# A change to a kernel

A Trainium2 kernel in raw Bass. Each change is traced through the code before it is run; then its result is given, and at the end why.

## The inputs

From the reference program:

~~~python
D_MODEL = 1024
BATCH = 1
SEQ = 1024
DEPTH = 2
DEC_BATCH = 8
DEC_SEQ = 4
PAST_LEN = 1024
PAGE_SIZE = 128
N_EVEN = (DEPTH + 1) // 2
N_ODD = DEPTH // 2
A_HEADS = 4
A_HEAD_DIM = D_MODEL // 8
A_WIDTH = A_HEADS * A_HEAD_DIM
A_CHUNK = 128
B_HEADS = 4
B_HEAD_DIM = D_MODEL // 8
B_WIDTH = B_HEADS * B_HEAD_DIM
B_CHUNK = 64
C_HEADS = 16
C_HEAD_DIM = D_MODEL // C_HEADS
C_WIDTH = C_HEADS * C_HEAD_DIM
C_QBLOCK = 128
C_BIAS_INIT = -7.0
FFN_HIDDEN = -(-8 * D_MODEL // (3 * 256)) * 256
DN_ALPHA = (2 * DEPTH) ** 0.25
DN_BETA = (8 * DEPTH) ** -0.25
LN_EPS = 1e-5
RMS_EPS = 1e-6
AB_SPLITS = [A_WIDTH, 2 * A_WIDTH, 2 * A_WIDTH + B_WIDTH, 2 * A_WIDTH + 2 * B_WIDTH, 2 * A_WIDTH + 3 * B_WIDTH]
AB_IN = 2 * A_WIDTH + 4 * B_WIDTH
kernel_name = 'hybrid_gmlp_hgrn2_stickbreak_step'
_drawn_inputs = setup_inputs
def setup_inputs(seed: int = 0) -> dict:
    key = jax.random.key(seed)
    ks = jax.random.split(key, 24)
    f32 = jnp.float32
    n = lambda i, shape: jax.random.normal(ks[i], shape, f32)
    n_pages = PAST_LEN // PAGE_SIZE
    n_pool = (DEC_BATCH * n_pages * 5) // 4
    page_table = jax.random.permutation(ks[5], n_pool)[:DEC_BATCH * n_pages].reshape(DEC_BATCH, n_pages).astype(jnp.int32)
    return {
        'x_prompt': n(0, (BATCH, SEQ, D_MODEL)),
        'x_sample': n(1, (DEC_BATCH, DEC_SEQ, D_MODEL)),
        'state_b': n(2, (N_EVEN, DEC_BATCH, B_HEADS, B_HEAD_DIM, B_HEAD_DIM)),
        'cache_k': n(3, (N_ODD, n_pool, PAGE_SIZE, C_HEADS, C_HEAD_DIM)),
        'cache_v': n(4, (N_ODD, n_pool, PAGE_SIZE, C_HEADS, C_HEAD_DIM)),
        'page_table': page_table,
        'ab_w_in': n(6, (N_EVEN, D_MODEL, AB_IN)) * D_MODEL ** -0.5,
        'ab_w_out': n(7, (N_EVEN, A_WIDTH + B_WIDTH, D_MODEL)) * ((A_WIDTH + B_WIDTH) ** -0.5 * DN_BETA),
        'a_w_s': n(8, (N_EVEN, A_HEADS, A_CHUNK, A_CHUNK)) * A_CHUNK ** -0.5,
        'a_b_s': 1.0 + 0.1 * n(9, (N_EVEN, A_HEADS, A_CHUNK)),
        'a_ln_g': 1.0 + 0.1 * n(10, (N_EVEN, A_WIDTH)),
        'a_ln_b': 0.1 * n(11, (N_EVEN, A_WIDTH)),
        'b_lb_logits': 0.5 * n(12, (DEPTH + 1, B_WIDTH)),
        'b_norm_g': 1.0 + 0.1 * n(13, (N_EVEN, B_HEAD_DIM)),
        'c_w_in': n(14, (N_ODD, D_MODEL, 3 * C_WIDTH)) * D_MODEL ** -0.5,
        'c_w_out': n(15, (N_ODD, C_WIDTH, D_MODEL)) * (C_WIDTH ** -0.5 * DN_BETA),
        'c_logit_bias': C_BIAS_INIT + 0.3 * n(23, (N_ODD, C_HEADS)),
        'ln1_g': 1.0 + 0.1 * n(16, (DEPTH, D_MODEL)),
        'ln1_b': 0.1 * n(17, (DEPTH, D_MODEL)),
        'ln2_g': 1.0 + 0.1 * n(18, (DEPTH, D_MODEL)),
        'ln2_b': 0.1 * n(19, (DEPTH, D_MODEL)),
        'ffn_w_gate': n(20, (DEPTH, D_MODEL, FFN_HIDDEN)) * D_MODEL ** -0.5,
        'ffn_w_up': n(21, (DEPTH, D_MODEL, FFN_HIDDEN)) * D_MODEL ** -0.5,
        'ffn_w_down': n(22, (DEPTH, FFN_HIDDEN, D_MODEL)) * (FFN_HIDDEN ** -0.5 * DN_BETA),
    }
def setup_inputs(seed=0):
    import zlib
    import numpy as np
    out = dict(_drawn_inputs(seed))
    spreads = {}
    factors = {'cache_k': 4.111, 'cache_v': 3.335, 'a_b_s': 2.845, 'b_norm_g': 3.702, 'c_logit_bias': 8.0}
    for name, (base, spread) in spreads.items():
        noise = np.random.default_rng([zlib.crc32(name.encode()), seed]).standard_normal(out[name].shape)
        drawn = base * np.exp(spread * noise) if base else spread * noise
        out[name] = jnp.asarray(drawn.astype(out[name].dtype))
    for name, factor in factors.items():
        out[name] = (out[name] * factor).astype(out[name].dtype)
    return out
~~~

## The kernel

This version passes the check below. Parts that the changes do not touch are left out, as marked.

~~~python
from contextlib import ExitStack
import concourse.bass as bass
from concourse import mybir
F32 = mybir.dt.float32
F32R = mybir.dt.float32r
I32 = mybir.dt.int32
ALU = mybir.AluOpType
ACT = mybir.ActivationFunctionType
AX = mybir.AxisListType.X
P = 128
D = 1024
KD = D // P
# ... lines 13 to 15 left out
NS = DEC * DQ
T = SEQ + NS
# ... lines 18 to 25 left out
NPAIR = 8
# ... lines 27 to 33 left out
AB_TILES = 6 * HB
TB = {"ab": 0, "about": AB_TILES}
_n = AB_TILES + KD
for _l in range(LAYERS):
    if _l == 1:
        TB["c"] = _n
        _n += 3 * NPAIR
        TB["cout"] = _n
        _n += KD
    for _g, (_b, _k) in enumerate(GROUPS):
        TB["up", _l, _g] = _n
        _n += 2 * _k
        TB["down", _l, _g] = _n
        _n += KD
N_TILES = _n
SLOT_LOADS = {_s: (_t // 2, _t // 2) for _s, _t in TB.items()}
PER_PAIR = 30
NSEG = NPAIR * PER_PAIR
SEQ_KEYS = []
for _i in ("new0", 7, 6, "new1", 5, "old0", 4, 3, 2, "old1", 1, 0):
    if _i in ("new0", "new1"):
        SEQ_KEYS += [(_k, int(_i[3]), 0) for _k in "AB"]
    elif _i in ("old0", "old1"):
# ... lines 57 to 59 left out
assert len(SEQ_KEYS) == PER_PAIR
def seg_of(G):
    return (G // PER_PAIR,) + SEQ_KEYS[G % PER_PAIR]
# ... lines 63 to 78 left out
def seg_at(hp, kind, b, i):
    return PER_PAIR * hp + SEQ_KEYS.index((kind, b, i))
QUADS = (("B", 0, 0), ("B", 1, 0), ("C", 0, 0), ("C", 1, 0))
KINDS = ("q", "k", "v")
# ... lines 83 to 89 stand in the diff
TAIL_BANK = (6, 7, 0)
HEAD = ((0, 0), (1, 0), (0, 1), (0, 2), (1, 1), (1, 2))
FIRST_BANKS = (0, 1, 2, 3, 4, 5, 2, 3, 6)
FIRST_PRODUCTS = (("q", 0), ("k", 0), ("q", 1), ("k", 1), ("q", 2), ("k", 2), ("v", 2), ("v", 1), ("v", 0))
# ... lines 94 to 98 left out
def piece_at(s):
    if s not in PIECE_SLOTS:
        return None
# ... lines 102 to 108 stand in the diff
def turns_at(hp, s):
    if s not in TURN_SLOTS:
        return []
    what, later, n = TURN_SLOTS[s]
    if hp + later >= NPAIR:
        return []
    return [(what, hp + later, n)]
TURN_LIST = [("page", 0, _n) for _n in range(4)] + [("vtok", 0, _n) for _n in (2, 1)]
for _hp in range(NPAIR):
    for _s in range(PER_PAIR):
        TURN_LIST += turns_at(_hp, _s)
TURN_NO = {_x: _n for _n, _x in enumerate(TURN_LIST)}
def hybrid_step(nc, x_prompt, x_sample, state_b, cache_k, cache_v, page_table, ab_w_in, ab_w_out, a_w_s, a_b_s,
# ... lines 122 to 125 left out
    with ctx:
        def sem(name):
            return ctx.enter_context(nc.semaphore(name))
# ... lines 129 to 132 left out
        R = place(ctx, "R", [P, KD, T])
        RAW = [place(ctx, f"RAW{s}", [P, KD, P]) for s in range(2)]
        WH = [place(ctx, f"WH{s}", [P, KD, P], F32R) for s in range(2)]
        WL = [place(ctx, f"WL{s}", [P, KD, P], F32R) for s in range(2)]
        ident = place(ctx, "ident", [P, P])
# ... lines 138 to 141 left out
        biasS = place(ctx, "biasS", [P, NPAIR])
        pt = place(ctx, "pt", [1, DEC * PAGES], I32)
        zero = place(ctx, "zero", [P, 1])
# ... lines 145 to 188 left out
        with ExitStack() as s:
            E = [place(s, f"E{i}", [P, 512]) for i in range(3)]
            L = [place(s, f"L{i}", [P, 512]) for i in range(3)]
# ... lines 192 to 199 left out
            PV = [place(s, f"PV{i}", [P, 4, P]) for i in range(4)]
            QF = place(s, "QF", [P, T])
            KF = place(s, "KF", [P, T])
# ... lines 203 to 209 stand in the diff
            HL = place(s, "HL", [P, KD, T], F32R)
            SG = [place(s, f"SG{i}", [P, CW]) for i in range(3)]
            HF = [place(s, f"HF{i}", [P, CW]) for i in range(3)]
# ... lines 213 to 230 left out
        banks = [ctx.enter_context(nc.psum_tensor(f"bank{i}", [P, 512], F32)) for i in range(8)]
        w_raw = [sem(f"w_raw{s}") for s in range(2)]
        w_split = sem("w_split")
# ... lines 234 to 296 left out
        q_hi = sem("q_hi")
        k_hi = sem("k_hi")
        q_rest = sem("q_rest")
# ... lines 300 to 309 left out
        zc = sem("zc")
# ... lines 311 to 315 left out
        w_ready = sem("w_ready")
        wt_tr = sem("wt_tr")
# ... lines 318 to 369 left out
        cv_v = cache_v[0].rearrange("g p h d -> g p (h d)")
        N_POOL = cache_k.shape[1]
        ckp_v, cvp_v = (a[0, 0].rearrange("(n p) h d -> p n (h d)", p=P) for a in (ck_prompt, cv_prompt))
# ... lines 373 to 380 stand in the diff
        def rows_of(n):
            return P if n < NP else NS
        def turned_result(n, b):
# ... lines 384 to 388 left out
        VBANK = (6, 7)
# ... lines 390 to 410 left out
        XP = flat(R)[:, 0:NP * D].rearrange("p (n d) -> p n d", n=NP)
        @block.sync
        def _(sp):
            def first_weight(j):
                sp.dma_start(RAW[j][:], w_ab[:, AB_COLS[j]]).then_inc(w_raw[j], 16)
# ... lines 416 to 442 left out
            def stream(stage, pairs, kb, k0, cols, first=0, pages=None):
                with sp.Fori(first, pairs) as j:
                    for s in range(2):
                        w, col = cols(j, s)
                        col = sp.snap(col)
                        sp.wait_ge(w_split, 2 * TB[stage] + 4 * j + 2 * s + 1)
                        sp.dma_start(RAW[s][:, 0:kb, :], w[:, bass.ds(col, 1), k0:k0 + kb]
                                     .rearrange("p n k c -> p (n k) c")).then_inc(w_raw[s], 16)
                    if pages is not None:
                        copy_pages(sp.snap(pages[1] * j + pages[0]), pages[1])
# ... lines 453 to 461 stand in the diff
                    return view[first:first + 4, :, P * hp:P * hp + P].rearrange("g p c -> p g c")
                def key_pages(hp, n):
                    q = 16 * hp + n
                    if hp >= NPAIR:
                        return
                    if q >= 2:
                        sp.wait_ge(turn_mm, TURN_NO["page", (q - 2) // 16, (q - 2) % 16] + 1)
# ... lines 469 to 506 left out
                for hp in range(NPAIR):
                    cols = slice(P * hp, P * hp + P)
                    sp.wait_ge(turn_ev, TURN_NO["vtok", hp, 0] + 1)
                    sp.dma_start(cvp_v[:, :, cols], VTOK[:, 0:NP, :]).then_inc(v_store, 16)
                    sp.dma_start(cvs_v[:, cols], VTOK[P - NS:P, NP, :]).then_inc(v_store, 16)
                    key_store(hp, 2)
                    key_pages(hp, 6)
                    value_pages(hp, 1)
                    for n in (7, 8, 9):
# ... lines 516 to 521 stand in the diff
                    key_store(hp, 0)
                    value_pages(hp, 2)
# ... lines 524 to 540 stand in the diff
                sp.dma_start(RAW[j % 2][:], w_ab[:, AB_COLS[j]]).then_inc(w_raw[j % 2], 16)
            with sp.Fori(1, HB) as h:
                for j, first in enumerate(AB_COLS):
                    col = sp.snap(h + first)
                    sp.wait_ge(w_split, 12 * h + 2 * j + 1)
                    sp.dma_start(RAW[j % 2][:], w_ab[:, bass.ds(col, 1)].rearrange("p n k c -> p (n k) c"))\
                      .then_inc(w_raw[j % 2], 16)
            for l in range(LAYERS):
                if l == 0:
# ... lines 550 to 556 stand in the diff
                        sp.wait_ge(pt_load, 16)
                    stream(("up", l, g), k, KD, 0, lambda j, s: ((w_gate[l], w_up[l])[s], j + b0),
                           pages=(2 * b0, 2) if l == 0 else None)
                    if (l, g) == (LAYERS - 1, 2):
                        sp.wait_ge(d_mm, 3 * (TB["down", l, g - 1] + KD) + 4)
                        sp.dma_start(gainY[:], ln2_g[l:l + 1, :].to_broadcast([P, D])).then_inc(y_load, 16)
                        sp.dma_start(biasY[:], ln2_b[l:l + 1, :].to_broadcast([P, D])).then_inc(y_load, 16)
# ... lines 564 to 572 left out
            sp.wait_ge(k_store, 96 * NPAIR)
            sp.wait_ge(v_store, 32 * NPAIR)
        @block.gpsimd
        def _(pool):
            nc.gpsimd.memset(zero[:], 0.0).then_inc(set_pool, 1)
            nc.gpsimd.memset(ident[:], 0.0).then_inc(set_pool, 1)
# ... lines 579 to 583 left out
            nc.gpsimd.affine_select(out=ident[:], in_=ident[:], compare_op=ALU.not_equal, fill=1.0, base=0,
# ... lines 585 to 604 left out
            def split(slot, kb, loads, before, used):
                pool.wait_ge(w_raw[slot], 16 * loads)
                pool.wait_ge(d_mm, 3 * used + 1)
                nc.gpsimd.tensor_tensor(WH[slot][:, 0:kb, :], RAW[slot][:, 0:kb, :],
                                        zero[:].to_broadcast([P, kb, P]), ALU.add).then_inc(w_split, 1)
                pool.wait_ge(w_split, before + 4)
                nc.gpsimd.tensor_tensor(WL[slot][:, 0:kb, :], RAW[slot][:, 0:kb, :],
                                        WH[slot][:, 0:kb, :].bitcast(F32), ALU.subtract).then_inc(w_split, 1)
# ... lines 613 to 636 left out
            def split_pair(stage, kb, j):
                n = TB[stage]
# ... lines 639 to 649 left out
            def attention_pool():
                pool.wait_ge(ln_norm, 24 * 2)
                nc.gpsimd.memset(QDZ[:], 0.0).then_inc(at_pool, 1)
                n0 = TB["c"]
                def split_part(hp, j, part):
                    m, k = n0 + 3 * hp + j, slice(part, part + 1)
                    s = m % 2
# ... lines 657 to 666 stand in the diff
                    else:
                        rest.then_inc(w_rest, 1)
                def place_queries(hp):
                    pool.wait_ge(at_pool, 1)
                    pool.wait_ge(p_ev, unit_of(hp, "q", 2) + 1)
                    if hp:
                        pool.wait_ge(z_mm, seg_at(hp - 1, "C", 1, 0) + 1)
                        pool.wait_ge(w_ready, PER_PAIR * (hp - 1) + 24 + 3)
                    for h in range(2):
                        r = slice(64 * h, 64 * h + 64)
                        nc.gpsimd.tensor_copy(QDZ[r, :, 4 * h:4 * h + 4],
                                              QF[r, SEQ:T].rearrange("p (n i) -> p n i", i=DQ)).then_inc(qd_ready, 1)
                    pool.wait_ge(qd_ready, 2 * hp + 2)
                for part in range(8):
                    split_part(0, 2, part)
# ... lines 682 to 684 left out
                pool.wait_ge(w_split, 2 * (n0 + 2) + 4)
                for part in range(8):
                    split_part(1, 0, part)
                for at in range(-2, NSEG):
                    G = at + 2
# ... lines 690 to 697 stand in the diff
                    if s == 24 and hp < NPAIR - 1:
# ... lines 699 to 706 stand in the diff
                if l == 0:
                    splits("about", 1, KD)
                    pool.wait_ge(d_mm, 3 * TB["about"] + 8)
                    splits("about", KD // 2, KD, 1)
                else:
                    attention_pool()
                    pool.wait_ge(d_mm, 3 * TB["cout"] + 8)
                    splits("cout", KD // 2, KD, 1)
                for g, (_, k) in enumerate(GROUPS):
                    if g == 0:
                        pool.wait_ge(d_mm, 3 * TB["up", l, 0] + 9)
# ... lines 718 to 724 left out
        def _(act):
# ... lines 726 to 778 left out
            def mixed_hi(c, half):
                nc.scalar.activation(HH[:, HALVES[half], CH[c]], R[:, HALVES[half], CH[c]], ACT.Copy).then_inc(m_hi, 1)
# ... lines 781 to 852 left out
            def attention_act():
                nc.scalar.preload_act_table_set("natural_log_exp_and_others")
                n0 = TB["c"]
                def take_product(hp, kind, c, bank):
                    u = unit_of(hp, kind, c)
                    act.wait_ge(d_mm, 3 * n0 + u + 5)
                    if kind == "q":
                        if hp:
                            act.wait_ge(q_rest, 3 * hp)
                            act.wait_ge(qd_ready, 2 * hp)
                        nc.scalar.activation(QF[:, CH[c]], bank[:, 0:CW], ACT.Copy, scale=0.125).then_inc(p_ev, 1)
                        return
                    if hp:
# ... lines 866 to 869 left out
                        else:
                            act.wait_ge(turn_mm, TURN_NO["vtok", hp - 1, 0] + 1)
                            act.wait_ge(k_store, 96 * hp)
                    nc.scalar.activation((KF if kind == "k" else VF)[:, CH[c]], bank[:, 0:CW], ACT.Copy).then_inc(p_ev, 1)
                def stack(hp, kind, c):
# ... lines 875 to 887 left out
                    for h in range(2):
                        r = slice(64 * h, 64 * h + 64)
                        last = nc.scalar.activation(QS[h][r, pc], QF[r, pc], ACT.Copy)
                    last.then_inc(q_hi, 1)
                def tokens_turned(what, hp, n):
                    turn = TURN_NO[what, hp, n]
                    act.wait_ge(turn_mm, turn + 1)
                    src = banks[7][:, 0:3 * P]
                    if what == "ktok":
                        if n == 0:
                            act.wait_ge(k_store, 96 * hp + 64)
                        nc.scalar.activation(KTOK[n % 2].rearrange("p n c -> p (n c)"), src, ACT.Copy).then_inc(turn_ev, 1)
# ... lines 900 to 904 left out
                            act.wait_ge(pv_mm, seg_at(hp - 1, "D", 1, 4) + 1)
                        act.wait_ge(v_store, 32 * hp)
                    nc.scalar.activation(VTOK[:, 3 * n:3 * n + 3, :].rearrange("p n c -> p (n c)"), src,
# ... lines 908 to 914 stand in the diff
                        act.wait_ge(w_ready, G - 2)
                    act.wait_ge(e_exp, G + 1)
                    nc.scalar.activation(l, e, ACT.Ln, bias=1.0).then_inc(e_ln, 1)
                def decayed(G):
                    w = keys_of(seg_of(G)[1], seg_of(G)[3])[1]
                    l = L[G % 3][:, 0:w]
                    act.wait_ge(s_ready, G + 1)
                    nc.scalar.activation(l, l, ACT.Exp, scale=-1.0).then_inc(decay, 1)
                def turned(G):
                    w = keys_of(seg_of(G)[1], seg_of(G)[3])[1]
                    act.wait_ge(wt_tr, G + 1)
# ... lines 926 to 928 left out
                def output(G):
# ... lines 930 to 934 left out
                    if kind == "F":
                        nc.scalar.activation(R[:, hp, P * i:P * i + P], O[n % 2], ACT.Copy).then_inc(po_ev[n % 2], 1)
# ... lines 937 to 940 left out
                def sample_output(hp, g):
                    turn = TURN_NO["out", hp, g]
                    act.wait_ge(turn_mm, turn + 1)
                    for h in range(2):
                        r = slice(64 * h, 64 * h + 64)
                        last = nc.scalar.activation(R[r, hp, SEQ + 16 * g:SEQ + 16 * g + 16].rearrange("p (j i) -> p j i", i=DQ),
# ... lines 947 to 958 left out
                tokens_turned("vtok", 0, 2)
                decayed(1)
                take_product(0, "v", 0, banks[FIRST_BANKS[8]])
                tokens_turned("vtok", 0, 1)
                for at in range(NSEG + 2):
                    if at + 2 < NSEG:
                        decayed(at + 2)
                    if 1 <= at <= NSEG:
                        hb, sb = divmod(at - 1, PER_PAIR)
                        piece = piece_at(sb)
                        if hb < NPAIR - 1 and piece and piece[2] == PIECES - 1:
# ... lines 970 to 972 left out
                    if at < NSEG:
                        turned(at)
                    if 1 <= at <= NSEG:
                        hb, sb = divmod(at - 1, PER_PAIR)
                        if hb < NPAIR - 1:
                            if sb in STACK_SLOTS:
                                stack(hb + 1, *STACK_SLOTS[sb])
                        for what, hp, n in turns_at(hb, sb):
                            if what in ("ktok", "vtok"):
# ... lines 982 to 988 left out
                act.wait_ge(k_store, 96 * NPAIR)
                act.wait_ge(v_store, 32 * NPAIR)
                for b in range(2):
                    act.wait_ge(po_ev[b], NPAIR * OUTPUTS // 2)
# ... lines 993 to 995 left out
            def norm_act(n, stage, first=None):
                l, o = n // 2, 2 * (n % 2)
                def square(c):
                    for i, k in enumerate(HALVES):
                        act.wait_ge(ln_cent, 6 * n + 2 * c + i + 1)
                        nc.scalar.activation(SQ[c][:, k, :], R[:, k, CH[c]], ACT.Square).then_inc(ln_sq, 1)
                def round_weights(i):
                    act.wait_ge(w_raw[i], 16 * (SLOT_LOADS[first][i] + 1))
                    act.wait_ge(d_mm, 3 * TB[stage] + 3 * KD - 2 + i + 5)
                    nc.scalar.activation(WH[i][:], RAW[i][:], ACT.Copy).then_inc(w_first, 1)
# ... lines 1006 to 1008 left out
                def affine(c):
                    for k in range(KD):
                        act.wait_ge(ln_norm, 24 * n + 8 * c + k + 1)
                        nc.scalar.activation(XH[:, k, CH[c]], R[:, k, CH[c]], ACT.Identity, bias=lnp[:, o + 1, l, k:k + 1]).then_inc(ln_aff, 1)
# ... lines 1013 to 1024 left out
            for l in range(LAYERS):
# ... lines 1026 to 1028 left out
                for g, (_, kg) in enumerate(GROUPS):
                    done = ffn_pairs[l, g]
                    if g:
                        act.wait_ge(d_mm, 3 * (TB["down", l, g - 1] + KD) + 4)
# ... lines 1033 to 1061 left out
        def _(dve):
# ... lines 1063 to 1085 left out
            v.tensor_copy(identR[:], ident[:]).then_inc(set_dve, 1)
# ... lines 1087 to 1095 left out
            v.tensor_tensor(lbw[:, 4:16].rearrange("p (r h) -> p r h", r=3), lbp[:, 0:12].rearrange("p (r h) -> p r h", r=3),
                            lbw[:, None, 0:4].to_broadcast([P, 3, 4]), ALU.subtract).then_inc(lb_max, 2)
# ... lines 1098 to 1103 left out
            v.tensor_copy(bsS[:], bsrow[:, :, None, 0:DQ].to_broadcast([1, HB, DEC, DQ])).then_inc(par_ev, 1)
# ... lines 1105 to 1115 left out
            v.tensor_tensor(lbw[:, 24:28], lbw[:, 4:8], lbw[:, 20:24], ALU.mult).then_inc(lb_own, 1)
            dve.wait_ge(lb_own, 4)
            v.tensor_scalar(lbw[:, 28:32], lbw[:, 24:28], -1.0, 1.0, ALU.mult, ALU.add).then_inc(lb_own, 1)
# ... lines 1119 to 1124 left out
            v.tensor_scalar(selv[:, 1:2], selv[:, 0:1], -1.0, 1.0, ALU.mult, ALU.add).then_inc(cap_dve, 1)
            v.tensor_scalar(oddb, cbias[:, 1:16:2], selv[:, 0:1], None, ALU.mult).then_inc(cap_dve, 1)
            dve.wait_ge(cap_dve, 5)
            v.scalar_tensor_tensor(out=biasS[:], in0=cbias[:, 0:16:2], scalar=selv[:, 1:2], in1=oddb,
                                   op0=ALU.mult, op1=ALU.add).then_inc(cap_dve, 3)
# ... lines 1130 to 1145 left out
            def decayed(h, i):
# ... lines 1147 to 1151 left out
                v.tensor_tensor(e[:, :, 1, :], e[:, :, 1, :], q[:, :, 1, :], ALU.mult).then_inc(x_ready, 1)
# ... lines 1153 to 1181 left out
            def front_dve(h):
                dve.wait_ge(d_ev, 18 * h + 9)
                v.tensor_scalar(K[:], K[:], lbw[:, bass.ds(h + 28, 1)], None, ALU.mult).then_inc(k_ready, 1)
                dve.wait_ge(f_ready, h + 1)
                v.tensor_tensor_scan(G[:], resets[:], G[:], 0.0, ALU.mult, ALU.add).then_inc(g_ready, 1)
# ... lines 1187 to 1194 left out
            def normed(h, c):
# ... lines 1196 to 1199 left out
                v.scalar_tensor_tensor(out=o, in0=o, scalar=lbp[:, 12:13], in1=STDB[:, CH[c]], op0=ALU.mult,
                                       op1=ALU.mult).then_inc(o_own, 1)
# ... lines 1202 to 1208 left out
            def levels_dve(h, before):
# ... lines 1210 to 1226 left out
                v.tensor_tensor(EX[1][:], EX[1][:], Q[:], ALU.mult).then_inc(x_ready, 1)
                dve.wait_ge(exp_ready, 11 * h + 9)
                v.tensor_tensor(EX[0][:], EX[0][:], K[:], ALU.mult).then_inc(x_ready, 1)
                take(h, 7)
            def tail_dve(h, nxt):
                turned(h, kt_tr, KT, kt_ready)
                def spread_values():
                    v.tensor_tensor(VX, VB[0:NS, NP:NP + 1, :].to_broadcast([NS, DEC, P]),
                                    sel[:, :, None].to_broadcast([NS, DEC, P]), ALU.mult).then_inc(vx_ready, 1)
                def sample_states(first_bank):
                    dve.wait_ge(o_mm, h + 2)
                    dve.wait_ge(exp_ready, 11 * h + 11)
                    v.tensor_tensor(S0[:], S0[:], DG[:, 1, :, None].to_broadcast([P, DEC, P]), ALU.mult).then_inc(sst_own, 1)
# ... lines 1240 to 1247 left out
                for t in range(NP + 1):
                    rows = P if t < NP else NS
                    dve.wait_ge(v_tr, 3 * h + min(t // 4, 2) + 1)
                    src = banks[VBANK[t // 4]][0:rows, (t % 4) * P:(t % 4) * P + P] if t < NP else banks[5][0:NS, 0:P]
                    v.bn_stats(bst[0:rows, t, :], src).then_inc(v_own, 1)
# ... lines 1253 to 1261 left out
                for t in range(1, NP):
                    dve.wait_ge(st_chain, 8 * h + t)
                    v.scalar_tensor_tensor(out=SS[:, t, :], in0=SS[:, t - 1, :], scalar=DG[:, 0, t:t + 1],
                                           in1=banks[3 + t // 4][:, (t % 4) * P:(t % 4) * P + P],
                                           op0=ALU.mult, op1=ALU.add).then_inc(st_chain, 1)
# ... lines 1267 to 1269 left out
                for t in range(NP + 1):
                    rows = P if t < NP else NS
                    src = banks[VBANK[t // 4]][0:rows, (t % 4) * P:(t % 4) * P + P] if t < NP else banks[5][0:NS, 0:P]
                    v.tensor_scalar(VT[0:rows, t, :], src, bmv[0:rows, t, 0:1], brs[0:rows, t:t + 1],
                                    ALU.subtract, ALU.mult).then_inc(v_own, 1)
                dve.wait_ge(v_own, 21 * h + 19)
                for part, (r, a, b) in enumerate(((P, 0, NP), (NS, NP, NP + 1))):
                    x = VT[0:r, a:b, :]
                    v.tensor_tensor(x, x, gainA[0:r, bass.ds(h, 1), :].to_broadcast([r, b - a, P]), ALU.mult).then_inc(v_own, 1)
                for part, (r, a, b) in enumerate(((P, 0, NP), (NS, NP, NP + 1))):
                    dve.wait_ge(v_own, 21 * h + 20 + part)
                    x = VT[0:r, a:b, :]
                    v.tensor_tensor(x, x, biasA[0:r, bass.ds(h, 1), :].to_broadcast([r, b - a, P]), ALU.add).then_inc(vt_ready, 1)
# ... lines 1283 to 1288 left out
                for b, c, o in ((6, slice(0, 512), 0), (7, slice(512, SEQ), 0), (5, slice(SEQ, T), 256)):
                    n = c.stop - c.start
                    last = v.tensor_tensor(R[:, bass.ds(h, 1), c].rearrange("p k t -> p (k t)"), U[:, c],
                                           banks[b][:, o:o + n], ALU.mult)
# ... lines 1293 to 1304 left out
            def mixed_lo(c, half, count):
                k = HALVES[half]
                dve.wait_ge(m_hi, count)
                v.tensor_tensor(HL[:, k, CH[c]], R[:, k, CH[c]], HH[:, k, CH[c]].bitcast(F32), ALU.subtract).then_inc(m_lo, 1)
# ... lines 1309 to 1318 left out
            def attention_dve():
                def stack_rest(hp, kind, c):
# ... lines 1321 to 1325 left out
                    for h in range(2):
                        a, b = slice(64 * h, 64 * h + 64), slice(64 - 64 * h, 128 - 64 * h)
                        if kind == "q":
                            last = v.tensor_tensor(QS[h][b, pc], QF[a, pc], QS[h][a, pc].bitcast(F32), ALU.subtract)
                        else:
                            last = v.tensor_tensor(KS[1][h][a, pc], KF[a, pc], KS[0][h][a, pc].bitcast(F32), ALU.subtract)
                    if kind == "q":
                        last.then_inc(q_rest, 1)
                    else:
                        last.then_inc(k_rest, 1)
                def pages_turned(hp, n):
                    turn = TURN_NO["page", hp, n]
                    dve.wait_ge(turn_mm, turn + 1)
                    if hp or n >= 4:
                        before = (hp, *QUADS[n // 4 - 1]) if n >= 4 else (hp - 1, *QUADS[3])
                        dve.wait_ge(z_mm, seg_at(*before) + 1)
                    v.tensor_copy(KTP[n % 4][:], banks[7][:]).then_inc(turn_ev, 1)
# ... lines 1343 to 1354 stand in the diff
                    else:
                        bias = biasS[:, hp:hp + 1] if kind in "BC" else cbias[:, 2 * hp + b:2 * hp + b + 1]
                        v.tensor_scalar(e, z, bias, ZCAP, ALU.add, ALU.min).then_inc(zc, 1)
                def suffix(G):
                    hp, kind, b, i = seg_of(G)
                    w = keys_of(kind, i)[1]
                    l = L[G % 3][:, 0:w][:, ::-1]
# ... lines 1362 to 1366 left out
                    if more:
                        dve.wait_ge(s_scan, sum(seg_of(x)[1] in "ABD" for x in range(G + 1)))
                        v.tensor_copy(carry, L[G % 3][:, 0:1]).then_inc(s_ready, 1)
# ... lines 1370 to 1381 left out
                for at in range(-4, NSEG + 2):
# ... lines 1383 to 1385 left out
                    if 1 <= at <= NSEG:
                        for what, hp, n in turns_at(*divmod(at - 1, PER_PAIR)):
                            if what == "page":
# ... lines 1389 to 1391 left out
                    if at + 4 < NSEG:
                        logit(at + 4)
                    if 0 <= at + 3 < NSEG:
# ... lines 1395 to 1397 left out
                    if 1 <= at <= NSEG:
                        hb, sb = divmod(at - 1, PER_PAIR)
                        if sb in STACK_SLOTS and hb < NPAIR - 1:
                            stack_rest(hb + 1, *STACK_SLOTS[sb])
                for i, (c, half) in enumerate(MIXED_PARTS):
                    mixed_lo(c, half, 6 + i + 1)
            def finish_rows(tail):
# ... lines 1405 to 1411 left out
                def gained(n):
# ... lines 1413 to 1416 left out
                    for b in range(2):
                        half = slice(512 * b, 512 * b + 512)
                        v.scalar_tensor_tensor(out=YT[n % 4][0:r, half], in0=turned_result(n, b), scalar=ymv[0:r, n, 0:1],
                                               in1=gainY[0:r, half], op0=ALU.subtract, op1=ALU.mult).then_inc(y_gain, 1)
# ... lines 1421 to 1435 left out
                v.scalar_tensor_tensor(out=YT[NP % 4][0:NS, :], in0=YT[NP % 4][0:NS, :], scalar=yrs[0:NS, NP:NP + 1],
                                       in1=biasY[0:NS, :], op0=ALU.mult, op1=ALU.add).then_inc(y_add[1], 1)
            def residual(stage, g, n=None, first=None, mixed=None):
# ... lines 1439 to 1443 left out
                def unit(k, c, u, bank, summed):
                    r, xh, xl = (a[:, bass.ds(k, 1), CH[c]].rearrange("p k t -> p (k t)") for a in (R, XH, XL))
                    dve.wait_ge(d_mm, 3 * TB[stage] + u + 5)
# ... lines 1447 to 1453 left out
                    v.scalar_tensor_tensor(out=r, in0=xh.bitcast(F32), scalar=ALPHA, in1=bank[:, 0:CW],
                                           op0=ALU.mult, op1=ALU.add).then_inc(res1, 1)
                    dve.wait_ge(res1, units[stage] + u + 4)
                    v.scalar_tensor_tensor(out=r, in0=xl.bitcast(F32), scalar=ALPHA, in1=r,
                                           op0=ALU.mult, op1=ALU.add).then_inc(res, 1)
# ... lines 1459 to 1482 left out
                def centre(c, i):
                    k = HALVES[i]
                    dve.wait_ge(ln_mean, 3 * n + c + 1)
                    v.scalar_tensor_tensor(out=R[:, k, CH[c]], in0=bcast(banks[3 + c][:, 0:CW]),
                                           scalar=-1.0 / D, in1=R[:, k, CH[c]], op0=ALU.mult, op1=ALU.add).then_inc(ln_cent, 1)
# ... lines 1488 to 1496 left out
                def scale(c):
                    dve.wait_ge(ln_rstd, 3 * n + c + 1)
                    for k in range(KD):
                        v.scalar_tensor_tensor(out=R[:, k, CH[c]], in0=R[:, k, CH[c]], scalar=lnp[:, o, l, k:k + 1], in1=RS[c],
                                               op0=ALU.mult, op1=ALU.mult).then_inc(ln_norm, 1)
                def weight_rest(i):
                    if first is not None:
                        dve.wait_ge(w_first, 2 * n + i + 1)
                        v.tensor_tensor(WL[i][:], RAW[i][:], WH[i][:].bitcast(F32), ALU.subtract).then_inc(w_split, 2)
# ... lines 1506 to 1533 left out
            for l in range(LAYERS):
# ... lines 1535 to 1537 left out
                for g, (_, kg) in enumerate(GROUPS):
                    done = ffn_pairs[l, g]
                    def gated(j, seen, up_bank):
                        for c in range(3):
# ... lines 1542 to 1544 left out
                            v.tensor_tensor(HF[c][:], SG[c][:], banks[up_bank + c][:, 0:CW], ALU.mult).then_inc(up_read, 1)
# ... lines 1546 to 1556 left out
        def _(pe):
# ... lines 1558 to 1575 left out
            def turn_parameters():
                pe.wait_ge(par_load, 16 * 11)
                t.transpose(banks[7][:, 0:64], PROWS, ident[0:64, 0:64]).then_inc(par_mm, 1)
                t.transpose(banks[7][:, 64:77], LROWS, ident[0:13, 0:13]).then_inc(par_mm, 1)
# ... lines 1580 to 1621 left out
            def turn(src, b0, b2, o2, done, last_after=None):
# ... lines 1623 to 1628 left out
                t.transpose(banks[b2][0:NS, o2:o2 + P], src[:, SEQ:T], ident[:]).then_inc(done, 1)
            def unit(h, x):
                j, c = divmod(x, 3)
                if c == 0:
                    pe.wait_ge(w_split, 12 * h + 2 * j + 5)
# ... lines 1634 to 1738 left out
            def attention_pe():
                n0 = TB["c"]
                def product_c(hp, kind, c, bank, piece=None, first_for=None):
                    m = n0 + 3 * hp + KINDS.index(kind)
                    s = m % 2
                    if not piece:
                        pe.wait_ge(w_split, 2 * m + 5)
# ... lines 1746 to 1759 left out
                def turn_pages(hp, n):
                    q = 16 * hp + n
                    to = turn_bank("page", hp, n)
                    pe.wait_ge(pk_load[q % 2], 16 * (q // 2 + 1))
                    for i in range(4):
                        last = t.transpose(to[:, P * i:P * i + P], PK[q % 2][:, i, :], ident[:])
                    last.then_inc(turn_mm, 1)
                def turn_tokens(what, hp, n):
                    src = KF if what == "ktok" else VF
# ... lines 1769 to 1771 left out
                    for b in range(3):
                        tok = slice(V_START[3 * n + b], V_START[3 * n + b] + P)
                        last = t.transpose(to[:, P * b:P * b + P], src[:, tok], ident[:])
                    last.then_inc(turn_mm, 1)
                def turn_output(hp, g):
# ... lines 1777 to 1779 left out
                    t.transpose(to[:, 0:P], OS[g][:], ident[:]).then_inc(turn_mm, 1)
                def logits(G):
# ... lines 1782 to 1786 left out
                    if kind in "DF":
                        if (kind, b, i) == ("D", 0, 7):
                            pe.wait_ge(q_rest, 3 * hp + (1 if hp else 3))
# ... lines 1790 to 1793 left out
                        if (kind, b, i) == ("D", 0, 5):
                            pe.wait_ge(q_rest, 3 * hp + 3)
# ... lines 1796 to 1802 left out
                    else:
# ... lines 1804 to 1806 left out
                        else:
                            pe.wait_ge(turn_ev, TURN_NO["page", hp, 4 * QUADS.index((kind, b, 0)) + 3] + 1)
# ... lines 1809 to 1812 left out
                def turn_weights(G):
                    _, kind, _, i = seg_of(G)
                    w = keys_of(kind, i)[1]
                    pe.wait_ge(w_ready, G + 1)
# ... lines 1817 to 1823 stand in the diff
                    if kind in "DF" and b == 0:
                        return
                    k0, w = keys_of(kind, i)
                    pe.wait_ge(wt_ev, G + 1)
# ... lines 1828 to 1831 left out
                    if G % PER_PAIR in (0, 3, 5):
                        pe.wait_ge(turn_ev, TURN_NO["vtok", hp, 2 - G % PER_PAIR // 2] + 1)
# ... lines 1834 to 1840 left out
                    elif kind == "A":
# ... lines 1842 to 1877 left out
                turn_tokens("vtok", 0, 2)
                first_product(8)
                turn_tokens("vtok", 0, 1)
                for at in range(NSEG + 1):
                    hp, s = divmod(at, PER_PAIR)
                    if at < NSEG:
# ... lines 1884 to 1888 left out
                    if at + 4 < NSEG:
# ... lines 1890 to 1932 left out
            def out_stage(stage, kb, mixed=None, n=None, gated=None):
# ... lines 1934 to 1940 left out
                if mixed is not None:
                    for i, half in enumerate(HALVES):
                        for s, c in (TAIL, HEAD)[i]:
                            if i == 0 and c == 0:
                                pe.wait_ge(w_split, 2 * TB[stage] + 2 * s + 5)
# ... lines 1946 to 1956 left out
                with pe.Fori(int(mixed is not None), KD // 2 - (n is not None)) as j:
                    for s in range(2):
                        for c in range(3):
                            if c == 0:
                                pe.wait_ge(w_split, 2 * TB[stage] + 4 * j + 2 * s + 5)
# ... lines 1962 to 1966 left out
                if n == LAST_LN:
                    for i, (s, c) in enumerate(TAIL):
                        if c == 0:
                            pe.wait_ge(w_split, 2 * TB[stage] + 2 * (KD - 2) + 2 * s + 5)
# ... lines 1971 to 1977 left out
                for i, (s, c) in enumerate(TAIL):
                    if c == 0:
                        pe.wait_ge(w_split, 2 * TB[stage] + 2 * (KD - 2) + 2 * s + 5)
# ... lines 1981 to 1989 left out
            for l in range(LAYERS):
# ... lines 1991 to 1993 left out
                for g, (_, kg) in enumerate(GROUPS):
# ... lines 1995 to 1997 left out
                    else:
                        for i, (s, c) in enumerate(TAIL):
                            if c == 0:
                                pe.wait_ge(w_split, 2 * TB[stage] + 2 * s + 5)
# ... lines 2002 to 2004 left out
                    with pe.Fori(int(g == 0), kg) as j:
                        for s in range(2):
                            for c in range(3):
                                if c == 0:
                                    pe.wait_ge(w_split, 2 * TB[stage] + 4 * j + 2 * s + 5)
# ... lines 2010 to 2036 left out
~~~

## The check

Each version is built for the chip and then run in the instruction-level simulator with its race detector on. The run must end, and the outputs must be finite and agree with the reference within bounds. A version can fail by a data race, a semaphore race, a deadlock, NaN or inf, wrong values, a read of memory that it has not written, or a refusal by the build. The simulator fills memory that was never written with NaN and refuses most reads of bytes that still belong to an earlier tile.

## Change 1, to the kernel above

~~~diff
--- before.py
+++ after.py
@@ -83,7 +83,7 @@
 CHUNK_ORDER = (2, 1, 0)
 PIECES = 3
 PIECE_SLOTS = [_s for _s in range(PER_PAIR) if _s not in (4, 8, 16)]
-STACK_SLOTS = {13: ("q", 2), 16: ("k", 2), 22: ("k", 1), 23: ("q", 1), 27: ("k", 0), 28: ("q", 0)}
+STACK_SLOTS = {13: ("q", 2), 16: ("k", 2), 21: ("k", 1), 22: ("q", 1), 26: ("k", 0), 27: ("q", 0)}
 Q_STACKS = [c for kind, c in STACK_SLOTS.values() if kind == "q"]
 K_STACKS = [c for kind, c in STACK_SLOTS.values() if kind == "k"]
 TAIL = tuple((_s, _c) for _c in range(3) for _s in range(2))
@@ -102,7 +102,7 @@
     u, piece = divmod(PIECE_SLOTS.index(s), PIECES)
     return KINDS[u // 3], CHUNK_ORDER[u % 3], piece
 TURN_SLOTS = {1: ("vtok", 0, 0), 2: ("ktok", 0, 2), 7: ("ktok", 0, 1), 12: ("ktok", 0, 0), 19: ("out", 0, 0),
-              22: ("page", 1, 0), 23: ("page", 1, 1), 24: ("page", 1, 2), 25: ("vtok", 1, 2), 26: ("page", 1, 3),
+              22: ("page", 1, 0), 23: ("page", 1, 1), 24: ("page", 1, 2), 25: ("page", 1, 3), 26: ("vtok", 1, 2),
               28: ("vtok", 1, 1), 29: ("out", 0, 1)}
 for _q, _s in ((1, 3), (2, 8), (3, 14)):
     TURN_SLOTS.update({_s + _n: ("page", 0, 4 * _q + _n) for _n in range(4)})
@@ -203,7 +203,9 @@
             VF = place(s, "VF", [P, T])
             QS = [place(s, f"QS{i}", [P, SEQ], F32R) for i in range(2)]
             KS = [[place(s, f"KS{n}{i}", [P, SEQ], F32R) for i in range(2)] for n in "HL"]
-        E += [RAW[1][:, 4 * i:4 * i + 4, :].rearrange("p k c -> p (k c)") for i in range(2)]
+        def weights_of(G):
+            n, idle = G % 5, R[:, NPAIR - 1, :] if G < NSEG - PER_PAIR else QF
+            return E[n] if n < 3 else idle[:, 512 * (n - 3):512 * (n - 2)]
         KTOK = [VF[:, 3 * P * i:3 * P * i + 3 * P].rearrange("p (n c) -> p n c", n=3) for i in range(2)]
         with ExitStack() as s:
             HH = place(s, "HH", [P, KD, T], F32R)
@@ -373,8 +375,6 @@
         cks_v, cvs_v = (a[0].rearrange("n t h d -> (n t) (h d)") for a in (ck_sample, cv_sample))
         ksc = nc.dram_tensor("k_by_sample", [DEC * PAGES, P, D], F32).ap()
         vsc = nc.dram_tensor("v_by_sample", [DEC * PAGES, P, D], F32).ap()
-        def raw_of(m):
-            return RAW[0 if TB["c"] + 4 <= m <= TB["c"] + 3 * NPAIR + 1 else m % 2]
         def prompt_columns(c):
             return slice(CW * c, min(CW * c + CW, SEQ)), min(CW * c + CW, SEQ) - CW * c
         LAST_LN = 2 * LAYERS - 1
@@ -453,9 +453,9 @@
             def attention_loads():
                 def tile(hp, j):
                     m = TB["c"] + 3 * hp + j
-                    sp.wait_ge(w_split, 2 * m + (3 if m > TB["c"] + 4 else 1))
+                    sp.wait_ge(w_split, 2 * m + 1)
                     src = w_c[:, hp + NPAIR * j] if hp < NPAIR else w_co[:, j]
-                    sp.dma_start(raw_of(m)[:], src).then_inc(w_raw[m % 2], 16)
+                    sp.dma_start(RAW[m % 2][:], src).then_inc(w_raw[m % 2], 16)
                 def page_view(view, hp, quad, j):
                     kind, g, _ = QUADS[quad]
                     first = PAGES * (4 * g + j) + (4 if kind == "B" else 0)
@@ -516,6 +516,7 @@
                         key_pages(hp, n)
                     if hp < NPAIR - 1:
                         tile(hp + 1, 2)
+                        tile(hp + 2, 0)
                     key_store(hp, 1)
                     for n in (10, 11, 12, 13):
                         key_pages(hp, n)
@@ -524,17 +525,16 @@
                     for n in (14, 15):
                         key_pages(hp, n)
                     if hp < NPAIR - 1:
+                        tile(hp + 2, 1)
                         spread_keys(hp + 1, 2)
                     for n in (0, 1):
                         key_pages(hp + 1, n)
                     value_pages(hp, 3)
                     if hp < NPAIR - 1:
-                        tile(hp + 2, 0)
                         spread_keys(hp + 1, 1)
                         for n in (2, 3, 4, 5):
                             key_pages(hp + 1, n)
                         value_pages(hp + 1, 0)
-                        tile(hp + 2, 1)
                         spread_keys(hp + 1, 0)
             for j in range(2, 6):
                 sp.wait_ge(w_split, 2 * j + 1)
@@ -550,7 +550,6 @@
                     stream("about", KD // 2, KD, 0, lambda j, s: (w_abo, 2 * j + s))
                 else:
                     attention_loads()
-                    sp.wait_ge(wt_tr, NSEG)
                     stream("cout", KD // 2, KD, 0, lambda j, s: (w_co, 2 * j + s), 1)
                 for g, (b0, k) in enumerate(GROUPS):
                     if l == 0 and g == 0:
@@ -657,10 +656,10 @@
                     if part == 0:
                         pool.wait_ge(w_raw[s], 16 * (m // 2 + 1))
                         pool.wait_ge(d_mm, 3 * n0 + unit_of(0, "q", 2) + 5 if m == n0 + 2 else 3 * m + 1)
-                    nc.gpsimd.tensor_tensor(WH[s][:, k, :], raw_of(m)[:, k, :], zero[:].to_broadcast([P, 1, P]),
+                    nc.gpsimd.tensor_tensor(WH[s][:, k, :], RAW[s][:, k, :], zero[:].to_broadcast([P, 1, P]),
                                             ALU.add).then_inc(w_part, 1)
                     pool.wait_ge(w_part, 8 * (3 * hp + j - 2) + part + 1)
-                    rest = nc.gpsimd.tensor_tensor(WL[s][:, k, :], raw_of(m)[:, k, :], WH[s][:, k, :].bitcast(F32),
+                    rest = nc.gpsimd.tensor_tensor(WL[s][:, k, :], RAW[s][:, k, :], WH[s][:, k, :].bitcast(F32),
                                                    ALU.subtract)
                     if part == 7:
                         rest.then_inc(w_split, 2)
@@ -690,8 +689,8 @@
                     if G < NSEG:
                         w = keys_of(seg_of(G)[1], seg_of(G)[3])[1]
                         pool.wait_ge(decay, G + 1)
-                        nc.gpsimd.tensor_tensor(E[G % 5][:, 0:w], E[G % 5][:, 0:w], L[G % 3][:, 0:w],
-                                                ALU.mult).then_inc(w_ready, 1)
+                        e = weights_of(G)[:, 0:w]
+                        nc.gpsimd.tensor_tensor(e, e, L[G % 3][:, 0:w], ALU.mult).then_inc(w_ready, 1)
                     if at < 0:
                         continue
                     hp, s = divmod(at, PER_PAIR)
@@ -699,8 +698,8 @@
                         place_queries(hp + 1)
                     if s < 8:
                         split_part(hp + 1, 1, s)
-                    if 10 <= s < 18 and hp < NPAIR - 1:
-                        split_part(hp + 1, 2, s - 10)
+                    if 11 <= s < 19 and hp < NPAIR - 1:
+                        split_part(hp + 1, 2, s - 11)
                     if 20 <= s < 28 and hp < NPAIR - 1:
                         split_part(hp + 2, 0, s - 20)
             for l in range(LAYERS):
@@ -908,7 +907,7 @@
                                          ACT.Copy).then_inc(turn_ev, 1)
                 def softplus(G):
                     w = keys_of(seg_of(G)[1], seg_of(G)[3])[1]
-                    e, l = E[G % 5][:, 0:w], L[G % 3][:, 0:w]
+                    e, l = weights_of(G)[:, 0:w], L[G % 3][:, 0:w]
                     act.wait_ge(zc, G + 1)
                     nc.scalar.activation(e, e, ACT.Exp).then_inc(e_exp, 1)
                     if G >= 3:
@@ -1343,12 +1342,10 @@
                 def logit(G):
                     hp, kind, b, i = seg_of(G)
                     w = keys_of(kind, i)[1]
-                    e, z = E[G % 5][:, 0:w], banks[G % 2][:, 0:w]
+                    e, z = weights_of(G)[:, 0:w], banks[G % 2][:, 0:w]
                     dve.wait_ge(z_mm, G + 1)
                     if G >= 5:
                         dve.wait_ge(wt_tr, G - 4)
-                    elif G >= 3:
-                        dve.wait_ge(w_split, 2 * TB["c"] + 11)
                     if kind == "A":
                         v.scalar_tensor_tensor(out=e, in0=z, scalar=biasS[:, hp:hp + 1], in1=capS[:, b, :],
                                                op0=ALU.add, op1=ALU.min).then_inc(zc, 1)
@@ -1817,7 +1814,7 @@
                     if G >= 2:
                         pe.wait_ge(wt_ev, G - 1)
                     for x in range(w // P):
-                        last = t.transpose(banks[2 + G % 2][:, P * x:P * x + P], E[G % 5][:, P * x:P * x + P], ident[:])
+                        last = t.transpose(banks[2 + G % 2][:, P * x:P * x + P], weights_of(G)[:, P * x:P * x + P], ident[:])
                     last.then_inc(wt_tr, 1)
                 def values(G):
                     hp, kind, b, i = seg_of(G)
~~~

### Trace

1. The hunks, in order.
   - `STACK_SLOTS`: k1, q1, k0, q0 move from 22, 23, 27, 28 to 21, 22, 26, 27.
   - `TURN_SLOTS`: page 3 of the next pair moves to 25, vtok 2 to 26.
   - `E += RAW[1]...` becomes `weights_of(G)`: E[0..2], else R[:, 7, 0:1024] for G < 210, QF from G = 210.
   - `raw_of` goes. `tile` waits `w_split` 2m+1 and loads RAW[m % 2].
   - SP issues `tile(hp + 2, 0)` and `tile(hp + 2, 1)` earlier, and `wt_tr, NSEG` goes before "cout".
   - Pool splits from RAW[s], with (hp+1, 2) at slots 11 to 18.
   - Pool, ACT, DVE and PE use `weights_of`, and the DVE `w_split` wait for G = 3, 4 goes.

2. Slot map. `SEQ_KEYS` has 30 entries: new0 0-1, block 7 2-5, block 6 6-9, new1 10-11, block 5 12-15, old0 16, block 4 17-20, block 3 21-22, block 2 23-24, old1 25, block 1 26-27, block 0 28-29. This is inferred from the count of 30 and the visible loop, whose middle is left out.

3. Stacks. Three chunks must cover T = 1056, so CW is taken as 352. QS and KS chunk 1 (352-703) are last read by block 2, slot 24; chunk 0 by block 0, slot 29. ACT and DVE run stack slot sb at `at` = 30*hb + sb + 1, so k1 at offset 22, q1 23, k0 27, q0 28. PE issues logits four ahead: by offset 22 those of 26, by 27 those of 31. Could a wait for those readers now hang? For k0 it needs logits 29, whose bank needs logit 27, which waits `wt_tr` 24 (offset by the pair). ACT has already passed `turned(27)`, which needs `wt_tr` 28. No cycle. The reader waits inside `stack` are left out. The sources are evacuated in time: pieces finish k1 at slot 17 and k0 at slot 20. Q and K orders stay 2, 1, 0.

4. Turns. Page 3 at 25 is copied by DVE at offset 26, after `z_mm` for C10 (slot 25), whose logits PE issued at offset 21. Vtok 2 reads V chunk 2, complete at slot 23. `TURN_NO` is rebuilt from the same table, so each wait follows the swap. SP's `key_pages(hp+1, 5)` waits for page 3, now earlier. Next-pair logits 31 need page 3 at PE offset 27; its copy is DVE offset 26. Values 30 need vtok 2, taken at ACT offset 27. Both hold.

5. RAW. PE waits `2*m + 5` for tile m, so m-2 complete means 2m+1: exactly what `tile` now waits, for the tile last held by RAW[m % 2]. Parity: TB["c"] = 24 + 8 + 44 + 24 = 100, taking the 22 FFN tiles in three groups (`LAYERS - 1, 2` names the last). First in-loop trip, hp = 0: tile(1,2) is m = 105, RAW[1], waiting for 103; tile(2,0) is 106, RAW[0], waiting for 104. The pool part reads `RAW[s]` after `w_raw[s]` reaches 16*(m//2+1). The part-7 subtract gives `w_split` only after every core has finished its share, and each core takes parts in order, so RAW is no longer read when it is reloaded.

6. Can the earlier `tile(hp + 2, 0)` block SP fatally? It waits for split (hp+1,1), pool slots 0 to 7. That split needs its tile, issued in SP's previous trip, and `d_mm` 3m+1, the products ended at slot 29 of the previous pair. Pool at slot 7 needs decay 9, hence logits 9, issued at PE 5. Pages 8 and 9 are requested before SP blocks. `tile(hp + 2, 1)` waits for split (hp+1,2), ending at slot 18; `key_store(hp, 0)` and `value_pages(hp, 2)` are already issued, while next-pair page 0 is first turned at 22 and quad 3 values are needed at 25. Split (hp+1,2) at slot 11 needs q products ending at slot 10; v starts at 21. No cycle in the printed part.

7. Last trips. hp = 6 loads tile(7,2), m = 123, then w_co 0 and 1, m = 124, 125. hp = 7 loads none. Pool splits (8,0) at pair 6 and (8,1) at pair 7. The "cout" stream starts at j = 1 with `w_split` 2*124+5, which is tile 124 split. The removed `wt_tr, NSEG` only protected weights lying in RAW[1]; none lie there now.

8. R as scratch, first use. logit(3) writes R[:, 7, 0:512]. Who still reads R there? ACT `affine` makes XH from it, and XL is made from it in left-out lines. PE's D,0,7 logits (G = 2) carry `q_rest, 3 * hp + (1 if hp else 3)` = 3: all three q chunks projected and stacked. Each projection contracts XH and XL over all k including 7. So `z_mm` 4 for G = 3 follows all those reads, replacing the removed wait. The new bytes are written by logit before any read.

9. R, last use. G = 208, 209 are the last scratch in R. Outputs of hp 7 into R[:, 7] begin with F of block 7 at G = 215, after products PE issues later than the transposes of 209, and PE matmuls complete in program order. `sample_output` writes columns 1024 and up, outside the scratch. Blocks 0-7 and both sample groups then rewrite the whole row before it is mixed.

10. QF from G = 210. G = 213 writes QF[:, 0:512], 214 writes 512:1024. These are logit calls at `at` = 209 and 210. Last readers of pair 7's QF are the q0 stack on ACT and `stack_rest` on DVE, sb = 27, `at` = 208. DVE therefore issues `stack_rest` before logit(213); with the old slot 28 it would have come after. ACT's read is ordered if `stack_rest` waits `q_hi`; that line is left out, but its own read of the ACT-written QS requires such an order. The DVE pair is a write after a read on one strict FIFO engine, whose next op does not start until the pipe empties, according to the Trainium skill on VectorE. Stale data there concerns reads after writes. `place_queries` reads only SEQ:T.

11. Could HL, lying over QF, be written too soon? Attention ends on ACT with the `po_ev` waits, which need the last values, after PE's transpose of G = 239. `mixed_hi` printed lines follow no earlier point, and `mixed_lo`, which writes HL, waits `m_hi`.

12. Operands: fp32 SBUF slices of width at most 512, legal for Pool, ACT, DVE and PE. Row 7 of R and QF both hold 1056 columns, so 1024 fits. No SBUF is added.

13. The riskiest new access is logit(213) over QF, closed by the q0 stack at slot 27 and DVE order; next is logit(3) over R, closed by `q_rest` 3. No fault is found in the printed lines; what remains is in the hidden stack waits and any hidden alias of R. A pass is expected.

Verdict before the run: it passes the check (chance of passing: 84 in 100).

### Result

The version failed with a data race.

~~~text
RaceCondition: Single-core race (core 0)
WRITE(QF) without proper synchronization with prior op READ(QF) which is DVE instruction #1756, but this WRITE is only synchronized with DVE instructions through #1754.
Prior Instruction I-11424 : DVE TensorTensor wait:S[q_hi]>=24 out=[dt.float32r@QS0_set+65536:[[1024, 64], [1, 352]]] in=[dt.float32@QF_set:[[1056, 64], [1, 352]], dt.float32@QS0_set:[[1024, 64], [1, 352]]] op=AluOpType.subtract 
Current Instruction I-11428 : DVE TensorScalarPtr wait:S[wt_tr]>=209 out=[dt.float32@QF_set:[[1056, 128], [1, 512]]] in=[dt.float32@bank1_set:[[512, 128], [1, 512]], dt.float32@cbias_set+15:[[16, 128], [1, 1]], 40] op0=AluOpType.add reverse0=False op1=AluOpType.min reverse1=False apply_transpose=False is_tensor_scalar_addr=False is_scalar_tensor_tensor=False is_tensor_tensor_scan=False negate_second_output=False  update:S[zc]++1
~~~

## Trying a fix

The message sets the write of `QF` by DVE I-11428, `logit(213)` (213 % 5 = 3, 512 columns, `wt_tr` >= 209), against the read by DVE I-11424, instruction #1756. That read is the `h` = 0 subtraction of `stack_rest(7, "q", 0)`, columns 0 to 351, `q_hi` >= 24. It runs at `at` = 208 and the write at 209. Both are on DVE, but the write is synchronized only through #1754: the queue order that step 10 relied on does not count. `weights_of` set this off by lending `QF` from `G` = 210. The write needs a wait for the reads' completion. The `h` = 1 subtraction adds the last `q_rest`, 3 * 8 = 24, so the wait belongs before `logit(213)`. It also covers chunks 1 and 2, which 213 and 214 overwrite.

~~~diff
--- before.py
+++ after.py
@@ -1347,4 +1347,6 @@
                     if G >= 5:
                         dve.wait_ge(wt_tr, G - 4)
+                    if G == NSEG - PER_PAIR + 3:
+                        dve.wait_ge(q_rest, 3 * NPAIR)
                     if kind == "A":
                         v.scalar_tensor_tensor(out=e, in0=z, scalar=biasS[:, hp:hp + 1], in1=capS[:, b, :],
~~~

`q_rest` reaches 24 only when the last `stack_rest` of pair 7 has finished, and the earlier subtractions precede it on DVE. Those instructions stand before the new wait, so it cannot block itself. ACT's reads are ordered through `q_hi` >= 24. The remaining risk lies after the point where the run stopped: the hand-over of `QF` to `HL`, outputs into row 7 of `R`, and the last loads of `RAW`, all judged ordered from the printed waits. Chance of passing: 90 in 100.

The patched version passed the check.

The patched version passed, so the wait cures the fault; it was not run on a chip. It keeps the change's lines and gives up only DVE's freedom to write `QF` before `stack_rest` completes. `logit(214)` follows the wait, and no other printed place needs one. The forecast's "all judged ordered from the printed waits" overstates: the guards of `output` (lines 930 to 934) and the placement of `HL` over `QF` are left out.

## Why change 1 failed

Queue order on DVE is no synchronization to this checker, a write after a read included. Before the change no printed DVE line of the attention wrote `QF`; the borrowed slots lay in `RAW[1]`.

On a chip, likely no harm (not run). In the Trainium skill's model of held Vector instructions, the `h` = 1 subtraction starts in other quadrants than `h` = 0 and is held; `logit(213)` at the latest is held too, through `cbias`.

The trace in hindsight. Step 10 reached the exact pair and closed it wrongly: "a write after a read on one strict FIFO engine, whose next op does not start until the pipe empties". It assumed that issue order satisfies the check. It also dropped the page's caveat that an instruction which is not held starts earlier, and never applied the held model that could have supported the chip side. Step 13 then named that access as riskiest and repeated "DVE order" as its closure.

Two printed facts pointed to the race. `last.then_inc(q_rest, 1)` marks the end of these reads, and no printed line of `logit` waited on it. Step 8 used `q_rest` to clear `G` = 3, but the same sum for pair 7 gives only 3 * 7 + 1 = 22, at `G` = 212 in the slot order of step 2. ACT, which writes `QF` in `take_product`, already waits `q_rest, 3 * hp` for every pair after the first.

Step 9's claim that F of block 7 comes at `G` = 215 rests on a key order that is partly left out. Step 3 gives `wt_tr` 24 for logit 27; `G - 4` gives 23, and its conclusion stands.

To carry over. When scratch moves into a buffer that the same Vector queue read shortly before, compute which completion count the new write's waits actually prove. This checker does not accept DVE queue order for a write after a read.
